# A change to a kernel

A Trainium2 kernel in Tile for eight cores. Each change is traced through the code before it is run; then its result is given, and at the end why.

## The inputs

From the reference program:

~~~python
D_MODEL = 2048
BATCH = 1
SEQ = 512
DEPTH = 1
ATT_HEADS = 8
ATT_HEAD_DIM = 128
ATT_WIDTH = ATT_HEADS * ATT_HEAD_DIM
DILATION_PATTERNS = ((128, 1), (512, 4), (2048, 16))
BLOCK = 128
MLSTM_HEADS = 4
MLSTM_HEAD_DIM = 256
MLSTM_WIDTH = MLSTM_HEADS * MLSTM_HEAD_DIM
MLSTM_CHUNK = 64
CONV_WIDTH = 4
NORM_EPS = 1e-6
IN_SPLITS = (ATT_WIDTH,) * 4 + (MLSTM_WIDTH,) * 5 + (2 * MLSTM_HEADS, D_MODEL, D_MODEL)
IN_COLS = sum(IN_SPLITS)
kernel_name = 'hybrid_dilated_attn_mlstm_block'
_drawn_inputs = setup_float32
def setup_float32(seed: int = 0) -> dict:
    key = jax.random.key(0)
    ks = jax.random.split(key, 16)
    nrm = jax.random.normal
    f32 = jnp.float32
    x = nrm(ks[0], (BATCH, SEQ, D_MODEL), f32)
    c = nrm(ks[1], (BATCH, D_MODEL), f32)
    norm_gain = 1.0 + 0.02 * nrm(ks[2], (DEPTH, D_MODEL), f32)
    w_ada = nrm(ks[3], (DEPTH, D_MODEL, 3 * D_MODEL), f32) * (0.5 * D_MODEL ** -0.5)
    b_ada = 0.02 * nrm(ks[4], (DEPTH, 3 * D_MODEL), f32)
    w_in = nrm(ks[5], (DEPTH, D_MODEL, IN_COLS), f32) * (D_MODEL ** -0.5)
    b_i = 0.1 * nrm(ks[6], (DEPTH, MLSTM_HEADS), f32)
    b_f = jnp.linspace(3.0, 6.0, MLSTM_HEADS, dtype=f32)[None] + 0.1 * nrm(ks[7], (DEPTH, MLSTM_HEADS), f32)
    b_gate_if = jnp.concatenate([b_i, b_f], axis=-1)
    conv_w = nrm(ks[8], (DEPTH, CONV_WIDTH, 2 * MLSTM_WIDTH), f32) * (CONV_WIDTH ** -0.5)
    conv_b = 0.02 * nrm(ks[9], (DEPTH, 2 * MLSTM_WIDTH), f32)
    mlstm_norm_gain = 1.0 + 0.02 * nrm(ks[10], (DEPTH, MLSTM_WIDTH), f32)
    w_proj_attn = nrm(ks[11], (DEPTH, ATT_WIDTH, D_MODEL), f32) * (ATT_WIDTH ** -0.5)
    w_proj_mlstm = nrm(ks[12], (DEPTH, MLSTM_WIDTH, D_MODEL), f32) * (MLSTM_WIDTH ** -0.5)
    w_out = nrm(ks[13], (DEPTH, D_MODEL, D_MODEL), f32) * (D_MODEL ** -0.5)
    final_gain = 1.0 + 0.02 * nrm(ks[14], (D_MODEL,), f32)
    return {'x': x, 'c': c, 'norm_gain': norm_gain, 'w_ada': w_ada, 'b_ada': b_ada, 'w_in': w_in,
            'b_gate_if': b_gate_if, 'conv_w': conv_w, 'conv_b': conv_b,
            'mlstm_norm_gain': mlstm_norm_gain, 'w_proj_attn': w_proj_attn,
            'w_proj_mlstm': w_proj_mlstm, 'w_out': w_out, 'final_gain': final_gain}
def setup_float32(seed=0):
    import zlib
    import numpy as np
    out = dict(_drawn_inputs(seed))
    spreads = {}
    factors = {'norm_gain': 8.0,
     'b_ada': 3.777,
     'conv_b': 200.0,
     'mlstm_norm_gain': 105.792,
     'final_gain': 19.955}
    for name, (base, spread) in spreads.items():
        noise = np.random.default_rng([zlib.crc32(name.encode()), seed]).standard_normal(out[name].shape)
        drawn = base * np.exp(spread * noise) if base else spread * noise
        out[name] = __import__('jax').numpy.asarray(drawn.astype(out[name].dtype))
    for name, factor in factors.items():
        out[name] = (out[name] * factor).astype(out[name].dtype)
    return out
def setup_inputs():
    return {k: jnp.asarray(v).astype(jnp.bfloat16) for k, v in setup_float32(0).items()}
~~~

## The kernel

This version passes the check below. Parts that the changes do not touch are left out, as marked.

~~~python
import numpy as np
import concourse.bass as bass
from concourse import mybir
from concourse.libnrt import ArmIdentity, PhysicalAddress, get_dma_mask_from_physical
BF = mybir.dt.bfloat16
F32 = mybir.dt.float32
ACT = mybir.ActivationFunctionType
ALU = mybir.AluOpType
AX = mybir.AxisListType
# ... lines 10 to 16 stand in the diff
    ident_np = np.eye(128, dtype=np.float32)
    c_i = np.arange(512)[None, :]
    p_i = np.arange(128)[:, None]
    delta = 384 + p_i - c_i
    cnt = ((delta >= 0) & (delta <= 128)).astype(np.float32)
    cnt += ((delta >= 0) & (delta % 4 == 0)).astype(np.float32)
    cnt += ((delta >= 0) & (delta % 16 == 0)).astype(np.float32)
    lcnt = np.where(cnt > 0, np.log(np.maximum(cnt, 1.0)), -1e30).astype(np.float32)
# ... lines 25 to 30 stand in the diff
    c_slope = nc.inline_tensor(np.ascontiguousarray(slopes_np), name="c_slope")
    c_tri = nc.inline_tensor(tri_np, name="c_tri")
    x, cvec, w_ada, w_in = ins["x"], ins["c"], ins["w_ada"], ins["w_in"]
    import contextlib
    st = contextlib.ExitStack()
    with st:
        cp = st.enter_context(tc.sbuf_pool(name="const", bufs=1))
        wp = st.enter_context(tc.sbuf_pool(name="wring", bufs=14))
        RS = [128, 16, 264]
        wk = st.enter_context(tc.sbuf_pool(name="work", bufs=2))
        ps = st.enter_context(tc.psum_pool(name="ps", bufs=5))
        pa = st.enter_context(tc.psum_pool(name="pa", bufs=3))
        big = []
        def load(out, in_, depth=3):
            d = nc.sync.dma_start(out=out, in_=in_)
            if len(big) >= depth:
                tc.add_manual_dep(
                    d.ins, big[-depth].ins.name,
                    mybir.DependencyInfo(mybir.DependencyClass.Sync, mybir.DependencyReason.DATA),
                    reason="queue depth")
            big.append(d)
# ... lines 52 to 92 stand in the diff
        identf = cp.tile([128, 128], F32, name="identf")
        slope = cp.tile([128, 2], F32, name="slope")
        tri = cp.tile([128, 128], BF, name="tri")
        lcnt_t = cp.tile([128, 512], F32, name="lcnt", tag="uall")
        def mids():
            nc.sync.dma_start(out=slope[:], in_=c_slope[bass.ds(pair, 1), :, :].rearrange("a p c -> (a p) c"))
            for qk in range(2):
                nc.sync.dma_start(out=crow[0:4, qk * 256:(qk + 1) * 256],
                                  in_=ins["conv_w"][0][:, bass.ds(pair * 256 + qk * 1024, 256)])
                nc.sync.dma_start(out=crow[4:5, qk * 256:(qk + 1) * 256],
                                  in_=ins["conv_b"][:, bass.ds(pair * 256 + qk * 1024, 256)])
            nc.sync.dma_start(out=crow[5:6, 0:256], in_=ins["mlstm_norm_gain"][:, bass.ds(pair * 256, 256)])
            nc.sync.dma_start(out=bif[:], in_=ins["b_gate_if"][0:1, :].partition_broadcast(128))
            nc.sync.dma_start(out=tri[:], in_=c_tri[:, :])
            nc.sync.dma_start(out=identf[:], in_=c_identf[:, :])
            nc.sync.dma_start(out=lcnt_t[:], in_=c_lcnt[:, :])
        wv = w_in[0].rearrange("(kt p) c -> p kt c", p=128)
        offs = [pair * 256 + role * 4096,
                pair * 256 + 1024 + role * 4096,
                pair * 256 + 2048 + role * 4096,
                pair * 256 + 3072 + role * 4096,
                (pair * 512 + 9224) * (1 - role) + (pair * 256 + 8192) * role,
                (pair * 512 + 9480) * (1 - role) + (pair * 512 + 11528) * role,
                pair * 512 + 11272]
# ... lines 117 to 140 stand in the diff
        wproj, wout = [], []
        for j in range(8):
            t = wp.tile(RS, BF, name=f"wpr{j}", tag="w")
            load(t[:, 0:8, 0:256], wpa[:, :, j * 256:(j + 1) * 256])
            load(t[:, 8:16, 0:256], wpm[:, :, j * 256:(j + 1) * 256])
            wproj.append(t)
        def load_wout(j, pool, tag):
            t = pool.tile(RS, BF, name=f"wou{j}", tag=tag)
            for hh in range(2):
                load(t[:, hh * 8:(hh + 1) * 8, 0:256], wo[:, hh * 8:(hh + 1) * 8, j * 256:(j + 1) * 256])
# ... lines 151 to 277 stand in the diff
                nc.tensor.matmul(p[:], lhsT=piece[:, k, c0:c0 + 128], rhs=hT[:, k, :], start=(k == 0), stop=(k == 15))
            return p
        def projN(piece, tt, n):
            p = ps.tile([128, n], F32, name="pn", tag="mm")
            for k in range(16):
                nc.tensor.matmul(p[:], lhsT=hT[:, k, tt * 128:(tt + 1) * 128], rhs=piece[:, k, 0:n],
                                 start=(k == 0), stop=(k == 15))
# ... lines 285 to 309 stand in the diff
                delta_t = ap.tile([128, 512], F32, name="delta")
                nc.gpsimd.iota(delta_t[:], [[-1, 512]], base=384, channel_multiplier=1,
                               allow_small_or_imprecise_dtypes=True)
                bias = []
                for h in range(2):
                    b = ap.tile([128, 512], F32, name=f"bias{h}")
                    nc.vector.scalar_tensor_tensor(out=b[:], in0=delta_t[:], scalar=slope[:, h:h + 1], in1=lcnt_t[:],
                                                   op0=ALU.mult, op1=ALU.add)
                    bias.append(b)
                sz = []
                qT, kT = first[0:2], first[2:4]
                vt = ap.tile([128, 4, 256], BF, name="vt")
                for tt in range(4):
                    nc.scalar.copy(vt[:, tt, :], projN(pieces[2], tt, 256)[:])
                mg_gemv()
                PT = []
                for h in range(2):
                    pt = ap.tile([128, 4, 512], BF, name=f"PT{h}")
                    PT.append(pt)
                    for tt in range(4):
                        n = (tt + 1) * 128
                        sp = pa.tile([128, n], F32, name="sp", tag="pa")
# ... lines 332 to 334 left out
                        nc.vector.scalar_tensor_tensor(out=sm[:], in0=sp[:], scalar=128.0 ** -0.5,
                                                       in1=bias[h][:, 512 - n:512], op0=ALU.mult, op1=ALU.add)
                        nm = ap2.tile([128, 1], F32, name="nm", tag="nm")
                        nc.vector.tensor_reduce(out=nm[:], in_=sm[:], axis=AX.X, op=ALU.max, negate=True)
                        pr = ap2.tile([128, n], BF, name="pr", tag="pr")
                        den = ap2.tile([128, 1], F32, name="den", tag="den")
                        nc.scalar.activation(out=pr[:], in_=sm[:], func=ACT.Exp, bias=nm[:], accum_out=den[:])
                        rd = ap2.tile([128, 1], F32, name="rd", tag="rd")
                        nc.vector.reciprocal(rd[:], den[:])
                        pn = ap2.tile([128, n], BF, name="pn2", tag="pn2")
                        nc.vector.tensor_scalar(out=pn[:], in0=pr[:], scalar1=rd[:], scalar2=0.5,
                                                op0=ALU.mult, op1=ALU.mult)
                        tp = pa.tile([128, tt + 1, 128], BF, name="ptp", tag="pa")
                        for s in range(tt + 1):
                            nc.tensor.transpose(tp[:, s, :], pn[:, s * 128:(s + 1) * 128], identb[:])
                        nc.vector.tensor_copy(pt[:, 0:tt + 1, tt * 128:(tt + 1) * 128], tp[:])
                for h in range(2):
                    p = projT(pieces[3], h * 128)
                    th = ap.tile([128, 512], BF, name=f"th{h}")
                    nc.scalar.activation(out=th[:], in_=p[:], func=ACT.Tanh, scale=0.5)
                    s = ap.tile([128, 512], BF, name=f"sz{h}")
                    nc.vector.scalar_tensor_tensor(out=s[:], in0=th[:], scalar=1.0, in1=p[:], op0=ALU.add, op1=ALU.mult)
                    sz.append(s)
                for h in range(2):
                    op = pa.tile([128, 512], F32, name="op", tag="pa")
# ... lines 360 to 362 left out
                    nc.vector.tensor_tensor(out=u[:, :, h, :], in0=op[:].rearrange("p (s t) -> p s t", t=64),
                                            in1=sz[h][:].rearrange("p (s t) -> p s t", t=64), op=ALU.mult)
                gate_tiles([(4, 0), (4, 128), (5, 0), (5, 128), (6, 0), (6, 128)])
          else:
            with tc.sbuf_pool(name="ml", bufs=1) as mp, tc.sbuf_pool(name="ml2", bufs=2) as mp2:
                nc.gpsimd.memset(gsh[:, :, 2:6, :], 0.0)
                hg = mp.tile([128, 2], F32, name="hg")
                nc.vector.tensor_scalar(out=hg[:].rearrange("p (a b) -> p a b", b=1), in0=ccol[:, 0:2, 5:6], scalar1=0.5,
                                        scalar2=None, op0=ALU.mult)
# ... lines 372 to 378 left out
                def conv(i):
                    p = first[i]
                    acc = mp2.tile([128, 512], F32, name="acc", tag="acc")
                    nc.scalar.activation(out=acc[:], in_=p[:], func=ACT.Identity, scale=ccol[:, i, 3:4], bias=ccol[:, i, 4:5])
                    for d in range(1, 4):
                        nc.vector.scalar_tensor_tensor(out=acc[:, d:], in0=p[:, 0:512 - d], scalar=ccol[:, i, 3 - d:4 - d],
                                                       in1=acc[:, d:], op0=ALU.mult, op1=ALU.add)
                    th = mp2.tile([128, 512], BF, name="cth", tag="cth")
                    nc.scalar.activation(out=th[:], in_=acc[:], func=ACT.Tanh, scale=0.5)
                    t = mp.tile([128, 512], BF, name=f"qk{i}")
                    nc.vector.scalar_tensor_tensor(out=t[:], in0=th[:], scalar=1.0, in1=acc[:], op0=ALU.add, op1=ALU.mult)
                    qk.append(t)
# ... lines 391 to 394 left out
                for tt in range(4):
                    p = projN(pieces[2], tt, 264)
                    nc.scalar.copy(va[:, tt, 0:256], p[:, 0:256])
                    nc.vector.tensor_tensor(out=ifs[:, tt, :], in0=p[:, 256:264], in1=bif[:], op=ALU.add)
                ig = mp.tile([128, 4], F32, name="ig")
                fg = mp.tile([128, 4], F32, name="fg")
                nc.vector.tensor_copy(ig[:].rearrange("p (a b) -> p a b", b=1), ifs[:, :, bass.ds(pair, 1)])
                nc.vector.tensor_copy(fg[:].rearrange("p (a b) -> p a b", b=1), ifs[:, :, bass.ds(pair + 4, 1)])
                ab = mp.tile([128, 4], F32, name="ab")
                nc.vector.scalar_tensor_tensor(out=ab[:], in0=fg[:], scalar=-1.0, in1=fg[:], op0=ALU.mult, op1=ALU.max)
                nc.scalar.activation(out=ab[:], in_=ab[:], func=ACT.Exp, scale=-1.0)
                nc.vector.tensor_scalar(out=ab[:], in0=ab[:], scalar1=1.0, scalar2=None, op0=ALU.add)
# ... lines 407 to 409 left out
                to = mp.tile([128, 4, 256], BF, name="to")
                def oproj(tt):
                    p = projN(pieces[3], tt, 256)
                    nc.scalar.activation(out=to[:, tt, :], in_=p[:], func=ACT.Tanh, scale=0.5)
                lfr = pa.tile([1, 512], F32, name="lfr", tag="pa")
                igr = pa.tile([1, 512], F32, name="igr", tag="pa")
# ... lines 416 to 420 left out
                nc.vector.tensor_tensor_scan(Br[:], onesr[:], lfr[:], 0.0, ALU.mult, ALU.add)
# ... lines 422 to 425 left out
                nc.vector.tensor_scalar(out=nMr[:], in0=nMr[:], scalar1=-1.0, scalar2=None, op0=ALU.mult)
# ... lines 427 to 429 left out
                nMp = pa.tile([128, 512], F32, name="nMp", tag="pa")
                nc.tensor.matmul(nMp[:], lhsT=ones1[:], rhs=nMr[:], start=True, stop=True)
                nMb = mp.tile([128, 512], F32, name="nMb")
                nc.scalar.copy(nMb[:], nMp[:])
                colp = pa.tile([128, 8], F32, name="colp", tag="pa")
# ... lines 435 to 440 left out
                nc.vector.tensor_scalar(out=col[:, 4:8], in0=colp[:, 4:8], scalar1=2.0, scalar2=None, op0=ALU.mult)
# ... lines 442 to 444 left out
                for s in range(4):
                    n = 512 - s * 128
                    dm = mp2.tile([128, n], F32, name="dm", tag="dm")
                    nc.vector.tensor_scalar(out=dm[:], in0=nMb[:, s * 128:512], scalar1=col[:, s:s + 1], scalar2=0.0,
                                            op0=ALU.add, op1=ALU.min)
                    D = mp2.tile([128, n], BF, name="D", tag="D")
                    nc.scalar.activation(out=D[:], in_=dm[:], func=ACT.Exp)
                    nc.vector.tensor_tensor(out=D[:, 0:128], in0=D[:, 0:128], in1=tri[:], op=ALU.mult)
                    sp = pa.tile([128, n], F32, name="sp2", tag="pa")
# ... lines 454 to 457 left out
                    nc.vector.scalar_tensor_tensor(out=w[:], in0=sp[:], scalar=1.0 / 64, in1=D[:], op0=ALU.mult, op1=ALU.mult)
                    W.append(w)
# ... lines 460 to 463 left out
                for tt in range(4):
                    nump = pa.tile([128, 257], F32, name="nump", tag="pa")
# ... lines 466 to 468 left out
                    nc.scalar.activation(out=r2[:, tt:tt + 1], in_=nump[:, 256:257], func=ACT.Abs, scale=2.0)
                    nc.vector.scalar_tensor_tensor(out=g[:, tt, :], in0=to[:, tt, :], scalar=1.0, in1=nump[:, 0:256],
                                                   op0=ALU.add, op1=ALU.mult)
# ... lines 472 to 475 left out
                nc.vector.reciprocal(rv[:], rv[:])
                t1 = mp.tile([128, 4], F32, name="t1")
                nc.vector.tensor_tensor(out=t1[:].rearrange("p (a b) -> p a b", b=1), in0=mv[:, :, 1:2],
                                        in1=rv[:].rearrange("p (a b) -> p a b", b=1), op=ALU.mult)
                nc.vector.tensor_tensor(out=t1[:], in0=t1[:], in1=rv[:], op=ALU.mult)
                nc.vector.tensor_scalar(out=t1[:], in0=t1[:], scalar1=EPS, scalar2=None, op0=ALU.add)
                nc.gpsimd.tensor_tensor(out=t1[:], in0=t1[:], in1=neghalf[:], op=ALU.pow)
                nc.vector.tensor_tensor(out=t1[:], in0=t1[:], in1=rv[:], op=ALU.mult)
                hz = mp.tile([128, 4, 256], BF, name="hz")
                for tt in range(4):
                    p = projN(pieces[4], tt, 256)
                    th = mp2.tile([128, 256], BF, name="zth", tag="zth")
                    nc.scalar.activation(out=th[:], in_=p[:], func=ACT.Tanh, scale=0.5)
                    sz = mp2.tile([128, 256], BF, name="szm", tag="szm")
                    nc.vector.scalar_tensor_tensor(out=sz[:], in0=th[:], scalar=1.0, in1=p[:], op0=ALU.add, op1=ALU.mult)
                    hn = mp2.tile([128, 256], BF, name="hn", tag="hn")
                    nc.vector.tensor_scalar(out=hn[:], in0=g[:, tt, :], scalar1=mv[:, tt, 0:1], scalar2=t1[:, tt:tt + 1],
                                            op0=ALU.subtract, op1=ALU.mult)
                    nc.vector.tensor_tensor(out=hz[:, tt, :], in0=hn[:], in1=sz[:], op=ALU.mult)
                for c in range(2):
                    tp = pa.tile([128, 512], BF, name="utp", tag="pa")
                    for tt in range(4):
                        nc.tensor.transpose(tp[:, tt * 128:(tt + 1) * 128], hz[:, tt, c * 128:(c + 1) * 128], identb[:])
                    nc.vector.tensor_scalar(out=u[:, :, c, :], in0=tp[:].rearrange("p (s t) -> p s t", t=64),
                                            scalar1=hg[:, c:c + 1], scalar2=None, op0=ALU.mult)
                gate_tiles([(5, 0), (5, 128)])
        lp = st.enter_context(tc.sbuf_pool(name="latep", bufs=1))
        for j in range(6, 8):
            load_wout(j, lp, f"w{j}")
        uall = cp.tile([128, 8, 2, 64], BF, name="uall", tag="uall")
        with tc.collective(replica_groups=GROUPS, shared_outs=[uall[:]], sems=1) as cc:
            (r,) = cc.sems
            inc = cc.remote_dma_broadcast_einops(uall[:].rearrange("p r c t -> p r (c t)"),
                                                 u[:].rearrange("p s c t -> p s (c t)"),
                                                 remote_sem=r, rearrange="R p S f -> S p R f")
            cc.wait_inc(r, inc, acquire=[uall[:]])
        gall = cp.tile([128, 8, 6, 64], BF, name="gall", tag="gall")
        with tc.collective(replica_groups=GROUPS, shared_outs=[gall[:]], sems=1) as cc:
            (r,) = cc.sems
            inc = cc.remote_dma_broadcast_einops(gall[:].rearrange("p r c t -> p r (c t)"),
# ... lines 516 to 529 stand in the diff
        for q in range(4):
            ya = ps.tile([128, 4, 64], F32, name="ya", tag="mm")
            yb = ps.tile([128, 4, 64], F32, name="yb", tag="mm")
            for which, yp in ((0, ya), (1, yb)):
                for d in range(4):
                    dt = q * 4 + d
                    w = wproj[dt // 2]
                    c0 = (dt % 2) * 128
                    for k in range(8):
# ... lines 539 to 545 stand in the diff
                                           in1=yb[:].rearrange("p a b -> p (a b)"), op0=ALU.add, op1=ALU.mult)
            m1 = mm[:, 0, :].rearrange("p (a b) -> p a b", b=64)
            m2 = mm[:, 1, :].rearrange("p (a b) -> p a b", b=64)
            nc.vector.tensor_tensor(out=mT[:, q * 4:(q + 1) * 4, :], in0=m1, in1=m2, op=ALU.add)
        onec = cp.tile([128, 1], BF, name="onec")
        nc.vector.memset(onec[:], 1.0)
        ssp = pa.tile([128, 1], F32, name="ssp", tag="pa")
        wf = late[:, 1, :].rearrange("p (a b) -> p a b", b=64)
        sq = late[:, 2, :].rearrange("p (a b) -> p a b", b=64)
        nc.scalar.activation(out=junk[:], in_=gcol[:, 0:1], func=ACT.Sqrt, scale=0.0, bias=epsc[:])
        for c0, n in ((0, 4), (4, 4), (8, 4), (12, 3), (15, 1)):
            op = ps.tile([128, n, 64], F32, name="opj", tag="mm")
            for d in range(n):
                dt = c0 + d
                w = wout[dt // 2]
                cc0 = (dt % 2) * 128
                for k in range(16):
                    nc.tensor.matmul(op[:, d, :], lhsT=w[:, k, cc0:cc0 + 128], rhs=mT[:, k, :], start=(k == 0), stop=(k == 15))
            rr = wk.tile([128, n, 64], F32, name="rr", tag="y", bufs=3)
            for d in range(n):
                nc.vector.scalar_tensor_tensor(out=rr[:, d, :], in0=op[:, d, :], scalar=gcol[:, c0 + d:c0 + d + 1],
                                               in1=xTm[:, c0 + d, :], op0=ALU.mult, op1=ALU.add)
            nc.scalar.activation(out=sq[:, c0:c0 + n, :], in_=rr[:], func=ACT.Square)
            if c0 < 12:
                for d in range(n):
                    nc.scalar.activation(out=wf[:, c0 + d, :], in_=rr[:, d, :], func=ACT.Copy,
                                         scale=pcol[:, 64 + c0 + d:65 + c0 + d])
            else:
                nc.vector.tensor_tensor(out=wf[:, c0:c0 + n, :], in0=rr[:],
                                        in1=pcol[:, 64 + c0:64 + c0 + n].unsqueeze(2).to_broadcast([128, n, 64]),
                                        op=ALU.mult)
        for half in range(2):
            for dt in range(16):
                nc.tensor.matmul(ssp[half * 64:(half + 1) * 64, :], lhsT=sq[:, dt, :], rhs=onec[:], start=(dt == 0), stop=(dt == 15))
        rs = cp.tile([128, 1], F32, name="rs")
        nc.scalar.activation(out=rs[:], in_=ssp[:], func=ACT.Sqrt, scale=1.0 / 2048, bias=epsc[:])
        nc.vector.reciprocal(rs[:], rs[:])
        fin = late[:, 3, :]
        for g in range(2):
            tp = ps.tile([128, 4, 128], BF, name="ftp", tag="mm")
            for half in range(2):
                for k in range(4):
                    dt = half * 8 + g * 4 + k
                    nc.tensor.transpose(tp[half * 64:(half + 1) * 64, k, :], wf[:, dt, :], identb[:])
            if g == 0:
                nc.vector.tensor_scalar(out=fin[:, 0:512], in0=tp[:].rearrange("p a b -> p (a b)"), scalar1=rs[:], scalar2=None, op0=ALU.mult)
            else:
                nc.scalar.activation(out=fin[:, 512:1024], in_=tp[:].rearrange("p a b -> p (a b)"), func=ACT.Copy, scale=rs[:])
        every = cp.tile([128, 8, 1024], BF, name="every", tag="hT")
# ... lines 595 to 598 left out
        with tc.collective(replica_groups=GROUPS, shared_outs=[every[:]], sems=1) as cc:
            (r,) = cc.sems
            for arm in tc.SwitchCoreId([ET.Pool], n=256):
# ... lines 602 to 604 left out
                if rank == 0:
                    cc.wait_entry_barrier(synchronizes=[every[:]])
                    total = sum(bin(get_dma_mask_from_physical(phys_of[(arm.node_id_4, base + j)], root)).count("1")
                                for j in range(1, 8))
                    cc.wait_inc(r, total, acquire=[every[:]])
                else:
                    dst = PhysicalAddress.from_phys(root, node_id=arm.node_id_4)
                    cc.remote_dma(every[:, rank, :], fin, remote_sem=r, pid=dst.pnc, routing_id=dst.rid,
                                  dma_engine_mask=get_dma_mask_from_physical(arm.pa.phys, root))
# ... lines 614 to 616 left out
        with tc.If(pid == 0):
            nc.sync.dma_start(out=ov[0][:, 1:8, :], in_=every[0:64, 1:8, :])
            nc.scalar.dma_start(out=ov[1][:, 1:8, :], in_=every[64:128, 1:8, :])
~~~

## The check

Each version is built for the chip and then run in the instruction-level simulator with its race detector on. The run must end, and the outputs must be finite and agree with the reference within bounds. A version can fail by a data race, a semaphore race, a deadlock, NaN or inf, wrong values, a read of memory that it has not written, or a refusal by the build. The simulator fills memory that was never written with NaN and refuses most reads of bytes that still belong to an earlier tile. Tile gives a tile its slot at its first write; tiles of one tag take their slots in the order in which the code first writes them, while other ready work may be reordered; a deadlock over slots is found when the kernel is built.

## Change 1, to the kernel above

~~~diff
--- before.py
+++ after.py
@@ -10,7 +10,8 @@
 GROUPS = [list(range(8))]
 EPS = 1e-6
 def input_shard_spec():
-    return {}
+    every = ("core_a", "core_b", "hbm")
+    return {"x": (None, every, None), "c": (None, every), "w_ada": (None, every, None)}
 def kernel(tc, ins, outs):
     nc = tc.nc
     import ml_dtypes
@@ -25,6 +26,8 @@
     slopes = 2.0 ** (-np.arange(1, 9, dtype=np.float32))
     slopes_np = -np.broadcast_to(slopes.reshape(4, 1, 2), (4, 128, 2)).astype(np.float32)
     tri_np = (p_i <= np.arange(128)[None, :]).astype(ml_dtypes.bfloat16)
+    pairs_np = (p_i // 2 == np.arange(128)[None, :] // 2).astype(np.float32)
+    c_pairs = nc.inline_tensor(pairs_np, name="c_pairs")
     c_identb = nc.inline_tensor(ident_np.astype(ml_dtypes.bfloat16), name="c_identb")
     c_identf = nc.inline_tensor(ident_np, name="c_identf")
     c_lcnt = nc.inline_tensor(lcnt, name="c_lcnt")
@@ -52,41 +55,41 @@
             return d
         def small(out, in_):
             return nc.scalar.dma_start(out=out, in_=in_)
-        ct = cp.tile([128, 16], BF, name="ct")
+        ET = mybir.EngineType
+        xr = wk.tile([128, 1024], BF, name="xr", tag="y", bufs=3)
+        ct = cp.tile([128, 2], BF, name="ct")
         identb = cp.tile([128, 128], BF, name="identb")
+        pairs = cp.tile([128, 128], F32, name="pairs")
         prow = cp.tile([80, 128], BF, name="prow")
-        wa_view = w_ada[0].rearrange("(p k) c -> p k c", p=128)
-        xt, wa = [], []
-        ET = mybir.EngineType
-        def load_x(i):
-            if i % 2 == 0:
-                xh = wp.tile(RS, BF, name=f"xh{i}", tag="w")
-                load_x.cur = xh[:].rearrange("p a b -> p (a b)")[:, 0:4096].rearrange("p (a b) -> p a b", a=2)
-            load(load_x.cur[:, i % 2, :], x[0][i * 128:(i + 1) * 128, :], depth=3)
-            xt.append(load_x.cur[:, i % 2, :])
+        wa_view = w_ada[0].rearrange("(p k) c -> p k c", k=2)
+        wa = []
+        yall = []
+        for i in range(2):
+            t = wp.tile(RS, BF, name=f"yall{i}", tag="w")
+            v = t[:].rearrange("p a b -> p (a b)")[:, 0:4096].rearrange("p (q r k t) -> p q r k t", q=2, r=8, k=4)
+            yall += [v[:, 0], v[:, 1]]
+        def load_wa(i, n):
+            t = wp.tile(RS, BF, name=f"wa{i}", tag="w")
+            v = t[:].rearrange("p a b -> p (a b)")[:, 0:4096].rearrange("p (k c) -> p k c", k=2)
+            for hh in range(n):
+                m = 2048 // n
+                load(v[:, :, hh * m:(hh + 1) * m], wa_view[:, :, i * 2048 + hh * m:i * 2048 + (hh + 1) * m], depth=4)
+            wa.append(v)
         with tc.manual_schedule(engines={ET.SP, ET.Activation}):
-            for i in range(3):
-                load_x(i)
+            nc.sync.dma_start(out=xr[:], in_=x[0].rearrange("t (h f) -> (t h) f", h=2))
+            small(pairs[:], c_pairs[:, :])
             small(identb[:], c_identb[:, :])
-            small(ct[:], cvec[0].rearrange("(p k) -> p k", p=128))
+            small(ct[:], cvec[0].rearrange("(p k) -> p k", k=2))
+            load_wa(0, 2)
+            load_wa(1, 2)
+            small(prow[0:16, :], ins["norm_gain"][0].rearrange("(a b) -> a b", b=128))
+            small(prow[16:64, :], ins["b_ada"][0].rearrange("(a b) -> a b", b=128))
+            small(prow[64:80, :], ins["final_gain"].rearrange("(a b) -> a b", b=128))
             pid = nc.partition_id()
             pair = nc.s_assert_within(pid >> 1, 0, 3)
             role = nc.s_assert_within(pid & 1, 0, 1)
             sw_index = {e: role for e in (ET.PE, ET.Activation, ET.DVE, ET.Pool)}
             tc.switch_hint(sw_index, 2, label="role")
-            for i in range(2):
-                t = wp.tile(RS, BF, name=f"wa{i}", tag="w")
-                for hh in range(2):
-                    load(t[:, hh * 8:(hh + 1) * 8, 0:256],
-                         wa_view[:, hh * 8:(hh + 1) * 8, bass.ds(pid * 256 + i * 2048, 256)])
-                wa.append(t)
-                if i == 0:
-                    nc.sync.dma_start(out=prow[0:16, :], in_=ins["norm_gain"][0].rearrange("(a b) -> a b", b=128))
-                    nc.sync.dma_start(out=prow[16:64, :], in_=ins["b_ada"][0].rearrange("(a b) -> a b", b=128))
-                    nc.sync.dma_start(out=prow[64:80, :], in_=ins["final_gain"].rearrange("(a b) -> a b", b=128))
-            load_x(3)
-            xmy = cp.tile([64, 2048], BF, name="xmy", tag="gall")
-            load(xmy[:], x[0][bass.ds(pid * 64, 64), :])
         crow = cp.tile([6, 512], BF, name="crow")
         nc.gpsimd.memset(crow[:], 0.0)
         bif = cp.tile([128, 8], BF, name="bif")
@@ -117,24 +120,133 @@
         offs[4] = pair * 512 + 9224 - role * (pair * 256 + 1032)
         offs[5] = pair * 512 + 9480 + role * 2048
         offs = [nc.s_assert_within(o, 0, 13320 - 256) for o in offs]
-        pieces = []
         with tc.manual_schedule(engines={ET.SP}):
-            for j in range(7):
-                if j == 2:
-                    wag = wp.tile(RS, BF, name="wag", tag="w")
-                    for hh in range(2):
-                        load(wag[:, hh * 8:(hh + 1) * 8, 0:256],
-                             wa_view[:, hh * 8:(hh + 1) * 8, bass.ds(pid * 256 + 4096, 256)])
+            pieces = [wp.tile(RS, BF, name=f"win{j}", tag="w") for j in range(2)]
+            for qq in range(4):
+                for j in range(2):
+                    load(pieces[j][:, qq * 4:(qq + 1) * 4, 0:256], wv[:, qq * 4:(qq + 1) * 4, bass.ds(offs[j], 256)])
+                if qq == 1:
+                    mids()
+            load_wa(2, 1)
+            for j in range(2, 7):
                 t = wp.tile(RS, BF, name=f"win{j}", tag="w")
-                if j == 1:
-                    mids()
                 if j == 2:
                     nc.sync.dma_start(out=t[:, :, 256:264], in_=wv[:, :, 9216:9224])
-                n = 4 if j == 0 else 2
-                for hh in range(n):
-                    load(t[:, hh * 16 // n:(hh + 1) * 16 // n, 0:256],
-                         wv[:, hh * 16 // n:(hh + 1) * 16 // n, bass.ds(offs[j], 256)])
+                for hh in range(2):
+                    load(t[:, hh * 8:(hh + 1) * 8, 0:256],
+                         wv[:, hh * 8:(hh + 1) * 8, bass.ds(offs[j], 256)])
                 pieces.append(t)
+        hT = cp.tile([128, 16, 512], BF, name="hT", tag="hT")
+        NQ = 4
+        ss = cp.tile([128, 2], F32, name="ss")
+        rstd = cp.tile([128, 1], F32, name="rstd")
+        neghalf = cp.tile([128, 4], F32, name="neghalf")
+        pcol = cp.tile([128, 80], F32, name="pcol")
+        modsh = cp.tile([128, 32], F32, name="modsh")
+        modall = cp.tile([128, 8, 32], F32, name="modall")
+        mods = cp.tile([128, 32], F32, name="mods")
+        modb = cp.tile([128, 48], F32, name="modb")
+        modS = mods[:, 0:16]
+        modA = mods[:, 16:32]
+        junk = cp.tile([128, 1], F32, name="junk")
+        xTm = cp.tile([128, 16, 64], BF, name="xTm")
+        epsc = cp.tile([128, 1], F32, name="epsc")
+        y = wk.tile([128, 1024], BF, name="yrow", tag="y", bufs=3)
+        yT = wk.tile([128, 16, 64], BF, name="yT", tag="y", bufs=3)
+        wz = cp.tile([128, 512], BF, name="wz")
+        ccol = cp.tile([128, 4, 6], F32, name="ccol")
+        def warm(n):
+            wps = ps.tile([128, 512], F32, name="warm_ps", tag="mm")
+            for _ in range(n):
+                nc.tensor.matmul(wps[:], lhsT=wz[:, 0:128], rhs=wz[:], start=True, stop=True)
+        with tc.manual_schedule(engines={ET.PE, ET.Activation, ET.DVE, ET.Pool}):
+            nc.vector.memset(epsc[:], EPS)
+            nc.vector.memset(wz[:], 0.0)
+            nc.gpsimd.memset(neghalf[:], -0.5)
+            nc.scalar.activation(out=junk[:], in_=epsc[:], func=ACT.Sqrt)
+            with tc.collective(replica_groups=GROUPS, shared_outs=[*yall, modall[:]], sems=NQ + 1) as cc:
+                def send_h(q):
+                    return cc.remote_dma_broadcast_einops(
+                        yall[q].rearrange("p r k t -> p r (k t)"),
+                        yT[:, q * 4:(q + 1) * 4, :].rearrange("p k t -> p (k t)"),
+                        remote_sem=cc.sems[q], repeat="R p f -> S p R f")
+                nc.scalar.activation(out=y[:, 0:512], in_=xr[:, 0:512], func=ACT.Square, accum_out=ss[:, 0:1])
+                nc.vector.scalar_tensor_tensor(out=y[:, 512:1024], in0=xr[:, 512:1024], scalar=1.0,
+                                               in1=xr[:, 512:1024], op0=ALU.mult, op1=ALU.mult, accum_out=ss[:, 1:2])
+                ssq = pa.tile([128, 1], F32, name="ssq", tag="pa")
+                for i in range(2):
+                    nc.tensor.matmul(ssq[:], lhsT=pairs[:], rhs=ss[:, i:i + 1], start=(i == 0), stop=(i == 1))
+                nc.scalar.activation(out=rstd[:], in_=ssq[:], func=ACT.Sqrt, scale=1.0 / 2048, bias=epsc[:])
+                nc.vector.reciprocal(rstd[:], rstd[:])
+                nc.scalar.activation(out=y[:, 512:1024], in_=xr[:, 512:1024], func=ACT.Copy, scale=rstd[:])
+                nc.vector.tensor_scalar(out=y[:, 0:512], in0=xr[:, 0:512], scalar1=rstd[:], scalar2=None, op0=ALU.mult)
+                def trans(src, dst):
+                    for g in range(2):
+                        tp = ps.tile([128, 4, 128], BF, name="tp", tag="mm")
+                        for k in range(4):
+                            j = g * 4 + k
+                            nc.tensor.transpose(tp[:, k, :], src[:, j * 128:(j + 1) * 128], identb[:])
+                        v = tp[:].rearrange("p k (t h) -> p h k t", h=2)
+                        nc.vector.tensor_copy(dst[:, g * 4:g * 4 + 4, :], v[:, 0])
+                        nc.scalar.copy(dst[:, 8 + g * 4:12 + g * 4, :], v[:, 1])
+                trans(y, yT)
+                incs = [send_h(0)]
+                mod_ps = pa.tile([128, 32], F32, name="mod_ps", tag="pa")
+                def gemv(m0, m1):
+                    for m in range(m0, m1):
+                        for k in range(2):
+                            nc.tensor.matmul(mod_ps[:, m:m + 1], lhsT=wa[m // 16][:, k, (m % 16) * 128:(m % 16 + 1) * 128],
+                                             rhs=ct[:, k:k + 1], start=(k == 0), stop=(k == 1))
+                warm(4)
+                gemv(0, 8)
+                pcol_ps = pa.tile([128, 80], BF, name="pcol_ps", tag="pa")
+                nc.tensor.transpose(pcol_ps[:], prow[:], identb[0:80, 0:80])
+                trans(xr, xTm)
+                warm(3)
+                gemv(8, 16)
+                nc.vector.tensor_copy(pcol[:], pcol_ps[:])
+                nc.vector.tensor_copy(modb[:], pcol[:, 16:64])
+                nc.vector.tensor_scalar(out=modb[:, 16:32], in0=modb[:, 16:32], scalar1=1.0, scalar2=None, op0=ALU.add)
+                warm(4)
+                gemv(16, 24)
+                warm(4)
+                gemv(24, 32)
+                nc.vector.tensor_copy(modsh[:], mod_ps[:])
+                minc = cc.remote_dma_broadcast_einops(modall[:], modsh[:], remote_sem=cc.sems[NQ], repeat="R p f -> S p R f")
+                for q in range(1, NQ):
+                    incs.append(send_h(q))
+                warm(15)
+                cc.wait_inc(cc.sems[NQ], minc, acquire=[modall[:]])
+                nc.vector.tensor_reduce(out=mods[:], in_=modall[:].rearrange("p r c -> p c r"), axis=AX.X, op=ALU.add)
+                nc.vector.tensor_tensor(out=mods[:], in0=mods[:], in1=modb[:, 0:32], op=ALU.add)
+                nc.vector.tensor_tensor(out=modA, in0=modA, in1=pcol[:, 0:16], op=ALU.mult)
+                fps = []
+                for i in range(4):
+                    fp = ps.tile([128, 512], F32, name="pj", tag="mm")
+                    fps.append(fp)
+                for q in range(NQ):
+                    cc.wait_inc(cc.sems[q], incs[q], acquire=[yall[q]])
+                    for k in range(q * 4, q * 4 + 4):
+                        if k % 3 != 2:
+                            nc.vector.tensor_scalar(out=hT[:, k, :].rearrange("p (r t) -> p r t", t=64), in0=yall[q][:, :, k % 4, :], scalar1=modA[:, k:k + 1],
+                                                    scalar2=modS[:, k:k + 1], op0=ALU.mult, op1=ALU.add)
+                        else:
+                            nc.scalar.activation(out=hT[:, k, :].rearrange("p (r t) -> p r t", t=64), in_=yall[q][:, :, k % 4, :], func=ACT.Identity, scale=modA[:, k:k + 1],
+                                                 bias=modS[:, k:k + 1])
+                    for i in range(4):
+                        for k in range(q * 4, q * 4 + 4):
+                            nc.tensor.matmul(fps[i][:], lhsT=pieces[i // 2][:, k, (i % 2) * 128:(i % 2) * 128 + 128],
+                                             rhs=hT[:, k, :], start=(k == 0), stop=(k == 15))
+                first = []
+                first_t = cp.tile([128, 4, 512], BF, name="first_t", tag="gall")
+                for i in range(4):
+                    t = first_t[:, i, :]
+                    nc.scalar.copy(t, fps[i][:])
+                    first.append(t)
+            ccol_ps = pa.tile([128, 4, 6], BF, name="ccol_ps", tag="pa")
+            for i in range(4):
+                nc.tensor.transpose(ccol_ps[:, i, :], crow[:, i * 128:(i + 1) * 128], identb[0:6, 0:6])
+            nc.vector.tensor_copy(ccol[:], ccol_ps[:])
         wpa = ins["w_proj_attn"][0].rearrange("(kt p) c -> p kt c", p=128)
         wpm = ins["w_proj_mlstm"][0].rearrange("(kt p) c -> p kt c", p=128)
         wo = ins["w_out"][0].rearrange("(kt p) c -> p kt c", p=128)
@@ -151,127 +263,6 @@
             wout.append(t)
         for j in range(6):
             load_wout(j, wp, "w")
-        ET = mybir.EngineType
-        hT = cp.tile([128, 16, 512], BF, name="hT", tag="hT")
-        ss = cp.tile([128, 8], F32, name="ss")
-        rstd = cp.tile([128, 4], F32, name="rstd")
-        neghalf = cp.tile([128, 4], F32, name="neghalf")
-        pcol = cp.tile([128, 80], F32, name="pcol")
-        b1 = cp.tile([128, 16], F32, name="b1")
-        modsh = cp.tile([128, 4], F32, name="modsh")
-        modall = cp.tile([128, 8, 4], F32, name="modall")
-        modA = cp.tile([128, 16], F32, name="modA")
-        modS = cp.tile([128, 16], F32, name="modS")
-        junk = cp.tile([128, 1], F32, name="junk")
-        xTm = cp.tile([128, 16, 64], BF, name="xTm")
-        epsc = cp.tile([128, 1], F32, name="epsc")
-        ys, mss = [], []
-        def sq(i, n):
-            y = wk.tile([128, 2048], BF, name="y", tag="y", bufs=3)
-            nc.scalar.activation(out=y[:, 0:n], in_=xt[i][:, 0:n], func=ACT.Square, accum_out=ss[:, i:i + 1])
-            nc.vector.scalar_tensor_tensor(out=y[:, n:2048], in0=xt[i][:, n:2048], scalar=1.0,
-                                           in1=xt[i][:, n:2048], op0=ALU.mult, op1=ALU.mult, accum_out=ss[:, 4 + i:5 + i])
-            ys.append(y)
-        def msq(i):
-            nc.vector.tensor_scalar(out=ss[:, 4 + i:5 + i], in0=ss[:, 4 + i:5 + i], scalar1=1.0 / 2048, scalar2=EPS,
-                                    op0=ALU.mult, op1=ALU.add)
-            nc.scalar.activation(out=rstd[:, i:i + 1], in_=ss[:, i:i + 1], func=ACT.Sqrt, scale=1.0 / 2048,
-                                 bias=ss[:, 4 + i:5 + i])
-            nc.vector.reciprocal(rstd[:, i:i + 1], rstd[:, i:i + 1])
-        def warm(n):
-            wps = ps.tile([128, 512], F32, name="warm_ps", tag="mm")
-            for _ in range(n):
-                nc.tensor.matmul(wps[:], lhsT=identb[:], rhs=xt[0][:, 0:512], start=True, stop=True)
-        def yy(i, n):
-            nc.vector.tensor_scalar(out=ys[i][:, 0:n], in0=xt[i][:, 0:n], scalar1=rstd[:, i:i + 1], scalar2=None, op0=ALU.mult)
-            if n < 2048:
-                nc.scalar.activation(out=ys[i][:, n:2048], in_=xt[i][:, n:2048], func=ACT.Copy, scale=rstd[:, i:i + 1])
-        tps = {}
-        def tr(i):
-            for g in range(4):
-                tp = ps.tile([128, 4, 128], BF, name="tp", tag="mm")
-                tps[(i, g)] = tp
-                for k in range(4):
-                    kt = g * 4 + k
-                    nc.tensor.transpose(tp[:, k, :], ys[i][:, kt * 128:(kt + 1) * 128], identb[:])
-        def ev(i):
-            for g in range(4):
-                dst = hT[:, g * 4:(g + 1) * 4, i * 128:(i + 1) * 128]
-                if g % 2 == 0:
-                    nc.vector.tensor_copy(dst, tps[(i, g)][:])
-                else:
-                    nc.scalar.copy(dst, tps[(i, g)][:])
-        with tc.manual_schedule(engines={ET.PE, ET.Activation, ET.DVE, ET.Pool}):
-            nc.gpsimd.memset(neghalf[:], -0.5)
-            nc.vector.memset(epsc[:], EPS)
-            nc.scalar.activation(out=junk[:], in_=epsc[:], func=ACT.Sqrt)
-            mod_ps = pa.tile([128, 4], F32, name="mod_ps", tag="pa")
-            def gemv(i):
-                for m in range(2):
-                    for k in range(16):
-                        nc.tensor.matmul(mod_ps[:, i * 2 + m:i * 2 + m + 1], lhsT=wa[i][:, k, m * 128:(m + 1) * 128],
-                                         rhs=ct[:, k:k + 1], start=(k == 0), stop=(k == 15))
-            sq(0, 1024)
-            warm(4)
-            msq(0)
-            sq(1, 1408)
-            yy(0, 2048)
-            tr(0)
-            warm(3)
-            msq(1)
-            ev(0)
-            yy(1, 2048)
-            sq(2, 1408)
-            tr(1)
-            warm(3)
-            msq(2)
-            ev(1)
-            gemv(0)
-            yy(2, 2048)
-            tr(2)
-            gemv(1)
-            pcol_ps = pa.tile([128, 80], BF, name="pcol_ps", tag="pa")
-            nc.tensor.transpose(pcol_ps[:], prow[:], identb[0:80, 0:80])
-            warm(5)
-            ev(2)
-            nc.vector.tensor_copy(modsh[:], mod_ps[:])
-            with tc.collective(replica_groups=GROUPS, shared_outs=[modall[:]], sems=1) as cc:
-                (r,) = cc.sems
-                inc = cc.remote_dma_broadcast_einops(modall[:], modsh[:], remote_sem=r, repeat="R p f -> S p R f")
-                sq(3, 1024)
-                xtps = []
-                for g in range(2):
-                    tp = pa.tile([128, 8, 64], BF, name="xtp", tag="pa")
-                    xtps.append(tp)
-                    for k in range(8):
-                        kt = g * 8 + k
-                        nc.tensor.transpose(tp[:, k, :], xmy[:, kt * 128:(kt + 1) * 128], identb[0:64, 0:64])
-                msq(3)
-                nc.vector.tensor_copy(pcol[:], pcol_ps[:])
-                nc.vector.tensor_scalar(out=b1[:], in0=pcol[:, 32:48], scalar1=1.0, scalar2=None, op0=ALU.add)
-                yy(3, 1536)
-                tr(3)
-                ev(3)
-                cc.wait_inc(r, inc, acquire=[modall[:]])
-            nc.vector.tensor_tensor(out=modA[:].rearrange("p (r j) -> p r j", j=2), in0=modall[:, :, 2:4],
-                                    in1=b1[:].rearrange("p (r j) -> p r j", j=2), op=ALU.add)
-            nc.vector.tensor_tensor(out=modA[:], in0=modA[:], in1=pcol[:, 0:16], op=ALU.mult)
-            nc.vector.tensor_tensor(out=modS[:].rearrange("p (r j) -> p r j", j=2), in0=modall[:, :, 0:2],
-                                    in1=pcol[:, 16:32].rearrange("p (r j) -> p r j", j=2), op=ALU.add)
-            for kt in range(16):
-                if kt % 3 != 2:
-                    nc.vector.tensor_scalar(out=hT[:, kt, :], in0=hT[:, kt, :], scalar1=modA[:, kt:kt + 1],
-                                            scalar2=modS[:, kt:kt + 1], op0=ALU.mult, op1=ALU.add)
-                else:
-                    nc.scalar.activation(out=hT[:, kt, :], in_=hT[:, kt, :], func=ACT.Identity, scale=modA[:, kt:kt + 1],
-                                         bias=modS[:, kt:kt + 1])
-            ccol_ps = pa.tile([128, 4, 6], BF, name="ccol_ps", tag="pa")
-            for g in range(2):
-                nc.vector.tensor_copy(xTm[:, g * 8:(g + 1) * 8, :], xtps[g][:])
-            for i in range(4):
-                nc.tensor.transpose(ccol_ps[:, i, :], crow[:, i * 128:(i + 1) * 128], identb[0:6, 0:6])
-            ccol = cp.tile([128, 4, 6], F32, name="ccol")
-            nc.vector.tensor_copy(ccol[:], ccol_ps[:])
         def projT(piece, c0):
             p = ps.tile([128, 512], F32, name="pj", tag="mm")
             for k in range(16):
@@ -285,25 +276,19 @@
             return p
         u = cp.tile([128, 8, 2, 64], BF, name="u")
         gsh = cp.tile([128, 8, 6, 64], BF, name="gsh")
-        mgsh = cp.tile([128, 2], F32, name="mgsh")
+        mgsh = cp.tile([128, 16], F32, name="mgsh")
         def mg_gemv():
-            mg_ps = pa.tile([128, 2], F32, name="mg_ps", tag="pa")
-            for m in range(2):
-                for k in range(16):
-                    nc.tensor.matmul(mg_ps[:, m:m + 1], lhsT=wag[:, k, m * 128:(m + 1) * 128], rhs=ct[:, k:k + 1],
-                                     start=(k == 0), stop=(k == 15))
+            mg_ps = pa.tile([128, 16], F32, name="mg_ps", tag="pa")
+            for m in range(16):
+                for k in range(2):
+                    nc.tensor.matmul(mg_ps[:, m:m + 1], lhsT=wa[2][:, k, m * 128:(m + 1) * 128], rhs=ct[:, k:k + 1],
+                                     start=(k == 0), stop=(k == 1))
             nc.vector.tensor_copy(mgsh[:], mg_ps[:])
         def gate_tiles(lst):
             for slot, (pc, c0) in enumerate(lst):
                 p = projT(pieces[pc], c0)
                 nc.scalar.activation(out=gsh[:, :, slot, :], in_=p[:].rearrange("p (s t) -> p s t", t=64),
                                      func=ACT.Tanh, scale=0.5)
-        first = []
-        first_t = cp.tile([128, 4, 512], BF, name="first_t", tag="gall")
-        for i in range(4):
-            t = first_t[:, i, :]
-            nc.scalar.copy(t, projT(pieces[i // 2], (i % 2) * 128)[:])
-            first.append(t)
         for arm_role in tc.Switch(sw_index, 2, hint="role"):
           if arm_role == 0:
             with tc.sbuf_pool(name="attn", bufs=1) as ap, tc.sbuf_pool(name="attn2", bufs=2) as ap2:
@@ -516,14 +501,14 @@
                                                  gsh[:].rearrange("p s c t -> p s (c t)"),
                                                  remote_sem=r, rearrange="R p S f -> S p R f")
             cc.wait_inc(r, inc, acquire=[gall[:]])
-        mgall = cp.tile([128, 8, 2], F32, name="mgall")
+        mgall = cp.tile([128, 8, 16], F32, name="mgall")
         with tc.collective(replica_groups=GROUPS, shared_outs=[mgall[:]], sems=1) as cc:
             (r,) = cc.sems
             inc = cc.remote_dma_broadcast_einops(mgall[:], mgsh[:], remote_sem=r, repeat="R p f -> S p R f")
             cc.wait_inc(r, inc, acquire=[mgall[:]])
         gcol = cp.tile([128, 16], F32, name="gcol")
-        nc.vector.tensor_tensor(out=gcol[:].rearrange("p (r j) -> p r j", j=2), in0=mgall[:],
-                                in1=pcol[:, 48:64].rearrange("p (r j) -> p r j", j=2), op=ALU.add)
+        nc.vector.tensor_reduce(out=gcol[:], in_=mgall[:].rearrange("p r c -> p c r"), axis=AX.X, op=ALU.add)
+        nc.vector.tensor_tensor(out=gcol[:], in0=gcol[:], in1=pcol[:, 48:64], op=ALU.add)
         nc.vector.tensor_scalar(out=gcol[:], in0=gcol[:], scalar1=0.5, scalar2=None, op0=ALU.mult)
         late = lp.tile([128, 4, 1024], BF, name="late")
         mT = late[:, 0, :].rearrange("p (a b) -> p a b", b=64)
@@ -539,7 +524,7 @@
                         nc.tensor.matmul(yp[:, d, :], lhsT=w[:, which * 8 + k, c0:c0 + 128],
                                          rhs=uall[:, 2 * (k // 2) + which, k % 2, :], start=(k == 0), stop=(k == 7))
             gf = gall[:].rearrange("p r c t -> p (r c t)")
-            mm = wk.tile([128, 3, 256], F32, name="mm3", tag="y", bufs=3)
+            mm = wk.tile([128, 2, 256], F32, name="mm3", tag="y", bufs=3)
             nc.vector.scalar_tensor_tensor(out=mm[:, 0, :], in0=gf[:, q * 768:q * 768 + 256], scalar=1.0,
                                            in1=ya[:].rearrange("p a b -> p (a b)"), op0=ALU.add, op1=ALU.mult)
             nc.vector.scalar_tensor_tensor(out=mm[:, 1, :], in0=gf[:, q * 768 + 256:q * 768 + 512], scalar=1.0,
~~~

### Trace

1. Hunks in order.
 - `input_shard_spec`: `x`, `c` and `w_ada` are split eight ways.
 - Constant `c_pairs`, 128x128 F32.
 - Head: `xr` (tag "y"), `ct` now [128,2], `pairs`, two `yall` tiles and `load_wa` tiles (tag "w"). `load_x` and `xmy` go.
 - Loads: `win0`/`win1` interleaved, `mids()` moved, `wa2` replaces `wag`.
 - New front block: pair norm, transposes, one collective with 5 semaphores, split gemv, four `fps` banks, `first_t`, `ccol`.
 - Old front block and old `first` loop removed.
 - `mgsh` and `mg_ps` to 16 columns, `mgall` to [128,8,16], `gcol` by a reduce.
 - `mm3` from 3 to 2 slices.

2. Shapes after sharding. `x[0]` is 64x2048; `"t (h f) -> (t h) f"` gives partition 2t+h with 1024 features. `cvec[0]` has 256 values and `k=2` leaves p=128. `w_ada[0]` is 256x6144, so `wa_view` is [128,2,6144], row 2p+k, the same split as `ct`. Each core thus holds a partial product over its 256 rows, and a sum over cores is required. `tensor_reduce` over r of `modall` supplies it.

3. Norm. Does each partition get its whole token's sum? `ss[:,0:1]` is written by ACT, `ss[:,1:2]` by DVE, each over 512 features. `pairs[p,q]` is 1 when p//2 equals q//2, so the two matmuls into `ssq` add both columns over both halves: 4 x 512 = 2048 features. Sqrt uses 1/2048 and `epsc`, memset earlier. `y` is then overwritten half by half, ACT and DVE swapping halves; Tile tracks these write-after-write pairs.

4. Transposes. Column 2t+h of `tp` is token t, half h. For g=0, `v[:, 0]` goes to k 0..3 and `v[:, 1]` to 8..11; for g=1 to 4..7 and 12..15. Feature h*1024+j*128+p is k=h*8+j, which matches. A bank fault: do DVE and ACT read one `tp` bank together? The Trainium skill's PSUM page says two engines reading one bank and quadrant collide, but both accesses belong to one tile and Tile serializes a same-bank pair of engines within a tensor. The 128-wide bf16 transposes have even runs on aligned words, so the two-at-a-time writes land properly.

5. Tag "y", 3 slots: `xr`, `y`, `yT`, first written in that order. `mm3` for q=0 needs a release. `xr` is last read by `trans(xr, xTm)` and `yT` by `send_h(3)`, both long before; no cycle. Each is 2048 bytes, as is `mm3` now (2x256x4); the slot of tag "y" was 4096 before.

6. Tag "w", 14 slots. First writes: `wa0`, `wa1`, `win0`, `win1`, `wa2`, `win2`..`win6` are ten; the two `yall` tiles come at the collective, making twelve. `wpr0` and `wpr1` take the last two free slots. The remaining twelve (`wpr2`..`wpr7`, `wou0`..`wou5`) need twelve releases. `wa0`/`wa1` end at `gemv(24, 32)`, `yall` at the modulation, `win0`/`win1` at `fps`, and the others in the arms. The old version also had twelve tiles ahead of `wpr0`. SP may wait on these slots, but the front block needs only loads issued before them. The call of `mg_gemv` in the else arm is in left-out lines.

7. PSUM. "mm" has 5: two `tp`, warm, two `tp`, four warms, then four `fps`. Every `tp` is evacuated before the modulation in DVE and ACT order, and a warm tile has no reader, so `fps[3]` finds a slot. Each `fps` is [128,512] F32, one bank, so four open groups do not clear one another's bits. "pa" has 3: `ssq`, `mod_ps`, `pcol_ps`; `ccol_ps` reuses a released one. In `mod_ps`, column m finishes both k before the next `start` clears the bank's bits, and clearing leaves data alone.

8. Engine order in the manual block. Does anything wait backwards? PE: `ssq`, transposes of y, warm, gemv, `pcol_ps`, transposes of xr, gemv, then `fps`. DVE: evacuation of yT, evacuation of xTm, `pcol`, `modsh`, then `mods`. The sends go q0, mods, q1..q3; the mods wait precedes the q waits. Every producer stands earlier than its consumer, and all cores run the same order.

9. Remote data. `yall[q]` is q of (q r k t), 8x4x64 elements; the send carries `yT[:, q*4:(q+1)*4, :]`, 256 elements per sender r. Reads come after `wait_inc(..., acquire=[yall[q]])`. Can one wait be met by another send? Quarters use `sems[0..3]` and mods `sems[4]`, one send each, so no. Reuse of a `yall` slot by a `wpr` load is after those reads. `shared_outs` lists all four views and `modall`.

10. Token order: `hT` column r*64+t needs rank r to hold rows r*64 onwards. Old `xmy` took rows `pid * 64`, and later `u[:, s]` goes to rank s, so `xTm` also needs that order. It hangs on how `("core_a", "core_b", "hbm")` maps to `partition_id`, which no printed line settles. For `c` and `w_ada` any common order sums the same.

11. Modulation. m 0..15 uses `wa[0]` columns 0..2047 (shift), 16..31 `wa[1]` (scale). `modb` is `pcol[:, 16:64]` with 1 added on 16:32, then `modA` is multiplied by `pcol[:, 0:16]`. This equals the old formula. `gcol` sums `mgall` and adds `pcol[:, 48:64]`, the gate bias. Reductions are F32 into F32.

12. Remaining names. `wz` is memset before any warm. `ccol` is written from `ccol_ps` after `crow`'s memset and DMAs. `mm` slice 2 has no printed reader. "gall" now serves `first_t` (4096 bytes) then `gall` (6144). Space: "y" shrinks by 6144 bytes; `pairs`, `wz`, `modall`, `mods`, `modb`, `mgall`, `mgsh` add about 3.3 KiB, so the total falls.

13. No fault found in the printed lines. The riskiest new access is the modulation's read of `yall[q]` in ring slots written by other cores, closed by `cc.wait_inc(cc.sems[q], incs[q], acquire=[yall[q]])`. The shard order stays the open point; a mismatch would give wrong values. A pass is expected.

Verdict before the run: it passes the check (chance of passing: 77 in 100).

### Result

The version passed the check.

## Why change 1 passed

A near version deadlocked:

~~~text
concourse.bass_interp.DeadlockException: Deadlock detected!
Tile wpr6_251 (needed by I-252, InstDMACopy from kernel.py::48) is waiting for a slot of tag 'w' of pool 'wring' (bufs=14); all of that tag's slots are held by wa2_214, win0_194, win1_195, win2_216, win3_220, win4_223, win5_226, win6_229, wpr0_233, wpr1_236, wpr2_239, wpr3_242, wpr4_245, wpr5_248.
If the tiles on a line above must be live at the same time, raise bufs= for their tag or give some of them another tag.
Core 0, ins I-255, InstDMACopy from kernel.py::48 deadlocked waiting for instruction I-252, InstDMACopy from kernel.py::48 to start in instruction I-255
[cut]
~~~

From that version to this one (the hunks that bear on the fault; 2 others are left out):

~~~diff
--- before.py
+++ after.py
@@ -136,20 +137,4 @@
                          wv[:, hh * 8:(hh + 1) * 8, bass.ds(offs[j], 256)])
                 pieces.append(t)
-        wpa = ins["w_proj_attn"][0].rearrange("(kt p) c -> p kt c", p=128)
-        wpm = ins["w_proj_mlstm"][0].rearrange("(kt p) c -> p kt c", p=128)
-        wo = ins["w_out"][0].rearrange("(kt p) c -> p kt c", p=128)
-        wproj, wout = [], []
-        for j in range(8):
-            t = wp.tile(RS, BF, name=f"wpr{j}", tag="w")
-            load(t[:, 0:8, 0:256], wpa[:, :, j * 256:(j + 1) * 256])
-            load(t[:, 8:16, 0:256], wpm[:, :, j * 256:(j + 1) * 256])
-            wproj.append(t)
-        def load_wout(j, pool, tag):
-            t = pool.tile(RS, BF, name=f"wou{j}", tag=tag)
-            for hh in range(2):
-                load(t[:, hh * 8:(hh + 1) * 8, 0:256], wo[:, hh * 8:(hh + 1) * 8, j * 256:(j + 1) * 256])
-            wout.append(t)
-        for j in range(6):
-            load_wout(j, wp, "w")
         hT = cp.tile([128, 16, 512], BF, name="hT", tag="hT")
         NQ = 4
@@ -264,4 +248,20 @@
                 nc.tensor.transpose(ccol_ps[:, i, :], crow[:, i * 128:(i + 1) * 128], identb[0:6, 0:6])
             nc.vector.tensor_copy(ccol[:], ccol_ps[:])
+        wpa = ins["w_proj_attn"][0].rearrange("(kt p) c -> p kt c", p=128)
+        wpm = ins["w_proj_mlstm"][0].rearrange("(kt p) c -> p kt c", p=128)
+        wo = ins["w_out"][0].rearrange("(kt p) c -> p kt c", p=128)
+        wproj, wout = [], []
+        for j in range(8):
+            t = wp.tile(RS, BF, name=f"wpr{j}", tag="w")
+            load(t[:, 0:8, 0:256], wpa[:, :, j * 256:(j + 1) * 256])
+            load(t[:, 8:16, 0:256], wpm[:, :, j * 256:(j + 1) * 256])
+            wproj.append(t)
+        def load_wout(j, pool, tag):
+            t = pool.tile(RS, BF, name=f"wou{j}", tag=tag)
+            for hh in range(2):
+                load(t[:, hh * 8:(hh + 1) * 8, 0:256], wo[:, hh * 8:(hh + 1) * 8, j * 256:(j + 1) * 256])
+            wout.append(t)
+        for j in range(6):
+            load_wout(j, wp, "w")
         def projT(piece, c0):
             p = ps.tile([128, 512], F32, name="pj", tag="mm")
~~~

The riskiest place is the order of first writes in tag "w", 14 slots. In this version the `wpr` and `wou` loads stand after the front block. Ten tiles come first (`wa0` to `wa2`, `win0` to `win6`), then the two `yall` tiles, first written at the collective. `wpr0` and `wpr1` can take the last two slots, and later loads wait for releases that the front block and then the arms make without them.

The near version put those loads ahead of the collective. Its message lists 14 holders: `wa2`, seven `win`, `wpr0` to `wpr5`. No `yall` is among them. `wa0` and `wa1` are absent too; their slots likely went to two of the `wpr` tiles. `wpr6` then needs a release. `win0` and `win1` are read by the `fps` matmuls, whose `rhs=hT[:, k, :]` comes from `yall[q]`. `yall` stands behind `wpr6` and `wou5` in the first-write order, so it gets no slot. The other holders are read in the arms or the final projections, later still. I-255 waiting for I-252 is the next tile's load behind it in the first-write order.

The rule, from the check's description, is that a tile gets its slot at its first write and that tiles of one tag are first written in code order; a slot comes free only after the last use of its tile. The message names the holders; the circle through `yall` is read from the code.

On a chip. No chip run of this version is shown, and a pass in the simulator leaves that open.

The trace in hindsight. Step 6 decided it: it put the two `yall` tiles ahead of `wpr0` and saw that "the front block needs only loads issued before them". Step 13 named another access as riskiest, the acquired read of `yall[q]`; the near run shows the slot order was the closer danger.

One false detail in step 6: "`wa0`/`wa1` end at `gemv(24, 32)`". `wa[m // 16]` makes `gemv(8, 16)` the last reader of `wa0`; only `wa1` ends at `gemv(24, 32)`.

Step 10 left the shard order open; the pass settles it for this check. The `mg_gemv` call in the else arm rests on left-out lines.

To carry over. When loads and remotely written tiles share a ring tag, list the first writes in code order and check that each tile whose readers free earlier slots gets its own slot before the loads that wait for those slots.
